# Two-layer transformer with windowed and differential attention, gated convolution and feed-forwards

A Trainium2 kernel in Tile, and a series of changes to it. Each change is traced through the code, then its result is given.

The kernel carries 1,024 prompt tokens and 128 sample tokens, cut into `NB` = 3 blocks of 384 columns, through an attention layer with two groups, a feed-forward layer, a gated convolution, a second feed-forward layer and a final norm. TensorE multiplies float32r high and low parts in `mm3`; VectorE, ScalarE and GpSimd split and scale, VectorE and ScalarE evacuate PSUM, and DMAs on the sync queue load weights and store results. During attention a `Loom` advances generators such as `sample`, `subln` and `token_v` by one step per pair of a projection product, which fixes the order in which the code writes their tiles. In `run` the norms, apart from the last block of the last one, are finished through `self.late`, whose counts go down by one at the end of every `mm3`. Tiles come from tagged pools; Tile derives every semaphore from their accesses and hands a slot on when all accesses of the earlier tile have ended.

## The inputs

The reference program's inputs, by name, type and shape:

~~~text
x_prompt: float32 [1, 1024, 1024]
x_sample: float32 [8, 16, 1024]
cache_a_k: float32 [1, 8, 256, 8, 64]
cache_a_v: float32 [1, 8, 256, 8, 64]
cache_b_k: float32 [1, 8, 256, 4, 2, 64]
cache_b_v: float32 [1, 8, 256, 4, 128]
state_conv: float32 [1, 8, 2, 1024]
norm_mix: float32 [2, 1024]
norm_ffn: float32 [2, 1024]
norm_final: float32 [1024]
w_attn_in: float32 [1, 1024, 3072]
w_attn_out: float32 [1, 1024, 1024]
rel_bias: float32 [1, 8, 257]
lambda_q1: float32 [1, 64]
lambda_k1: float32 [1, 64]
lambda_q2: float32 [1, 64]
lambda_k2: float32 [1, 64]
subln_g: float32 [1, 128]
w_conv_in: float32 [1, 1024, 3072]
conv_w: float32 [1, 3, 1024]
w_conv_out: float32 [1, 1024, 1024]
w_ffn_gate: float32 [2, 1024, 2816]
w_ffn_up: float32 [2, 1024, 2816]
w_ffn_down: float32 [2, 2816, 1024]
~~~

## The kernel

This version passes the check below. Parts that the changes do not touch are left out, as marked.

~~~python
import heapq
import math
from contextlib import ExitStack
import numpy as np
import concourse.bass as bass
import concourse.tile as tile
from concourse import mybir
from concourse.masks import make_identity
F32 = mybir.dt.float32
F32R = mybir.dt.float32r
I32 = mybir.dt.int32
AF = mybir.ActivationFunctionType
ALU = mybir.AluOpType
DRAM = bass.MemoryType.DRAM
PSUM = bass.MemoryType.PSUM
P = 128
D = 1024
SEQ = 1024
DB, DS = 8, 16
NS = DB * DS
T = SEQ + NS
NB = 3
BLK = T // NB
KT = D // P
FF = 2816
FT = FF // P
PAST = 256
HD = 64
NHA, NHB = 8, 4
EPS = 1e-6
NEG = -1e30
LAM_INIT = 0.8 - 0.6 * math.exp(-0.0)
NY = 8
CHUNKS = (4, 4, 4, 4, 2, 4)
PACE = 4.25
LAG = 8
SUMS = 5
DLAG = 16
SLAG = 10
NLAG = 15
ETAG = {"sq": "ot", "ssq": "se", "diag": "pT", "rb": "rb"}
TURN = 6
RBUFS = {"st": 6, "k": 2, "q": 2, "v": 4, "pT": 2, "ot": 2, "kc": 1, "vc": 1, "se": 3, "os": 2, "ks": 1, "qbd": 2, "vn": 1,
         "smask": 1, "bmask": 1, "rb": 3}
GBUFS = ({"bias": 2, "sb": 1, "e": 9}, {"tab": 2, "e": 5})
class Loom:
    def __init__(self):
        self.now, self.n, self.heap = 0, 0, []
    def spawn(self, gen, wait=0):
        self.n += 1
        heapq.heappush(self.heap, (self.now + wait, self.n, gen))
    def step(self):
        self.now += 1
        while self.heap and self.heap[0][0] <= self.now:
            at, n, gen = heapq.heappop(self.heap)
            wait = next(gen, None)
            if wait is not None:
                heapq.heappush(self.heap, (at + wait, n, gen))
    def drain(self):
        while self.heap:
            self.step()
class Banks:
    def __init__(self, tc, name, bufs):
        self.tc, self.name, self.bufs = tc, name, bufs
    def __enter__(self):
        self.stack = ExitStack().__enter__()
        self.pools = {t: self.stack.enter_context(self.tc.tile_pool(name=f"{self.name}{t}", bufs=n, space=PSUM, reuse_waits="tile")) for t, n in self.bufs.items()}
        return self
    def __exit__(self, *a):
        return self.stack.__exit__(*a)
    def tile(self, shape, dt, tag, name):
        return self.pools[tag].tile(shape, dt, tag=tag, name=name)
class K:
    def __init__(self, ctx, tc, i, o):
        self.tc, self.nc, self.i, self.o = tc, tc.nc, i, o
        self.ctx = ctx
        pool = lambda name, bufs, **kw: ctx.enter_context(tc.tile_pool(name=name, bufs=bufs, **kw))
        self.cp = pool("const", 1)
        self.tp = pool("tmp", 2)
        self.dp = pool("scratch", 1, space=DRAM)
        self.n = 0
        self.late = []
    def slot(self, name, shape=(P, T), dt=F32):
        self.n += 1
        return self.yp.tile(list(shape), dt, tag="y", name=f"{name}_{self.n}", bufs=NY)
    def tmp(self, name, shape, dt=F32, bufs=2):
        self.n += 1
        return self.tp.tile(list(shape), dt, tag=name, name=f"{name}_{self.n}", bufs=bufs)
    def get(self, tag, name, shape, dt=F32):
        self.n += 1
        pool, bufs = (self.rp, RBUFS[tag]) if tag in RBUFS else (self.gp, self.gbufs[tag])
        return pool.tile(list(shape), dt, tag=tag, name=f"{name}_{self.n}", bufs=bufs)
    def stage(self, name, dt=F32):
        return self.get("rb" if name == "rb" else "st", name, (P, BLK), dt)
    def early(self, name, dt=F32):
        return self.get(ETAG[name], name, (P, BLK), dt)
    def small(self, name, dt=F32):
        self.n += 1
        return self.bp.tile([P, BLK], dt, tag=name, name=f"{name}_{self.n}", bufs={"rb": 4, "sq": 4, "ssq": 4}.get(name, 2))
    def psum(self, pp, tag, shape=(P, BLK)):
        self.n += 1
        return pp.tile(list(shape), F32, tag=tag, name=f"ps_{tag}_{self.n}")
    def consts(self):
        nc, i, cp = self.nc, self.i, self.cp
        self.ident = cp.tile([P, P], F32, name="ident")
        make_identity(nc, self.ident)
        self.ones = cp.tile([P, P], F32, name="ones")
        nc.vector.memset(self.ones, 1.0)
        self.onesr = cp.tile([P, P], F32R, name="onesr")
        nc.vector.tensor_copy(self.onesr, self.ones)
        self.g = cp.tile([P, 5, KT], F32, name="gains")
        nc.sync.dma_start(self.g, i["gains"])
    def weights(self, src, spare=None):
        nc = self.nc
        self.n += 1
        n = self.n
        raw = self.wp.tile([P, 8, P], F32, tag="wr", name=f"wr_{n}", bufs=2)
        nc.sync.dma_start(raw, src)
        if spare is None:
            hi = self.wp.tile([P, 8, P], F32R, tag="wh", name=f"wh_{n}", bufs=self.wbufs)
            lo = self.wp.tile([P, 8, P], F32R, tag="wl", name=f"wl_{n}", bufs=self.wbufs)
        else:
            hi, lo = spare("wh", (P, 8, P)), spare("wl", (P, 8, P))
        nc.scalar.copy(hi, raw)
        nc.vector.tensor_tensor(lo, raw, hi.bitcast(F32), ALU.subtract)
        return hi, lo
    def mm3(self, ps, pairs, step=None):
        nc = self.nc
        n = len(pairs)
        for j, (wh, wl, xh, xl) in enumerate(pairs):
            nc.tensor.matmul(ps, wh, xh, start=(j == 0), stop=False)
            nc.tensor.matmul(ps, wh, xl, start=False, stop=False)
            nc.tensor.matmul(ps, wl, xh, start=False, stop=(j == n - 1))
            if step is not None:
                step()
        for late in self.late:
            late[0] -= 1
        due = [late for late in self.late if late[0] <= 0]
        self.late = [late for late in self.late if late[0] > 0]
        for late in due:
            late[1]()
    def product(self, ps, w, h, c, step=None):
        self.mm3(ps, [(w[0][:, k, :], w[1][:, k, :], h[k][0][:, c], h[k][1][:, c]) for k in range(KT)], step)
    def begin_norm(self, gi, htile, pp, tag, tmp=None, early=False):
        return {"gi": gi, "h": [None] * KT, "rb": [None] * NB, "acc": [None] * NB, "new": htile, "pp": pp, "tag": tag, "tmp": tmp or self.small, "early": early}
    def norm_tile(self, st, m, b, xb):
        nc = self.nc
        c = slice(b * BLK, (b + 1) * BLK)
        if st["new"] is not None:
            if st["h"][m] is None:
                st["h"][m] = (st["new"]("hh"), st["new"]("hl"))
            hi, lo = st["h"][m]
            gs = self.g[:, st["gi"], m:m + 1]
            if st["early"] and m % 2:
                nc.gpsimd.tensor_scalar(hi[:, c], xb, gs, 1.0, ALU.mult, ALU.mult)
            else:
                nc.scalar.activation(hi[:, c], xb, AF.Copy, scale=gs)
            nc.vector.scalar_tensor_tensor(lo[:, c], xb, gs, hi[:, c].bitcast(F32), ALU.mult, ALU.subtract)
        if not st["early"]:
            self.norm_sum(st, m, b, xb)
    def norm_sum(self, st, m, b, xb):
        nc = self.nc
        tp = st["tmp"]
        sq = tp("sq")
        nc.scalar.activation(sq, xb, AF.Square)
        if st["new"] is None:
            nc.scalar.activation(xb, xb, AF.Copy, scale=self.g[:, st["gi"], m:m + 1])
        if st["acc"][b] is None:
            st["acc"][b] = sq
        else:
            acc = tp("ssq")
            eng = nc.vector if (st["early"] and m > 2) or (st["new"] is None and (m % 2 or m > 5)) else nc.gpsimd
            eng.tensor_tensor(acc, st["acc"][b], sq, ALU.add)
            st["acc"][b] = acc
        if m == KT - 1:
            if st["early"]:
                self.norm_end(st, b)()
            elif st["new"] is not None:
                self.late.append([SUMS, lambda: self.late.append([1, self.norm_end(st, b)])])
            elif b < NB - 1:
                self.late.append([2, lambda: self.late.append([3, self.norm_end(st, b)])])
            else:
                rest = self.norm_end(st, b)
                while self.late:
                    self.late.pop(0)[1]()
                rest()
    def norm_end(self, st, b):
        tp = st["tmp"]
        ps = self.sums(st["pp"], st["tag"], st["acc"][b])
        r = self.rstd(ps[:, :3], D, *[self.tmp(t, (P, 3)) for t in "vty"])
        dg = self.diagonals(r, tp)
        def rest():
            q = self.spread(st["pp"], st["tag"], dg)
            rb = st["rb"][b] = tp("rb")
            self.nc.scalar.copy(rb, q)
            if "then" in st:
                st["then"](b, q, rb)
        return rest
    def sums(self, pp, tag, sq):
        ps = self.psum(pp, tag)
        for j in range(3):
            self.nc.tensor.matmul(ps[:, j:j + 1], sq[:, j * P:(j + 1) * P], self.ones[:, 0:1], start=True, stop=True)
        return ps
    def rstd(self, sums, width, v, t, y):
        ve = self.nc.vector
        ve.tensor_scalar(v, sums, 1.0 / width, EPS, ALU.mult, ALU.add)
        ve.tensor_scalar(t.bitcast(I32), v.bitcast(I32), 1, None, ALU.logical_shift_right)
        ve.tensor_scalar(y.bitcast(I32), t.bitcast(I32), -1.0, float(0x5F3759DF), ALU.mult, ALU.add)
        for _ in range(3):
            ve.scalar_tensor_tensor(t, y, -0.5, y, ALU.mult, ALU.mult)
            ve.tensor_tensor(t, t, v, ALU.mult)
            ve.scalar_tensor_tensor(y, t, 1.5, y, ALU.add, ALU.mult)
        return y
    def diagonals(self, r, tp):
        nc = self.nc
        parts = self.tmp("rp", (P, 2, 3), F32R)
        nc.vector.tensor_copy(parts[:, 0], r)
        nc.vector.tensor_tensor(parts[:, 1], r, parts[:, 0].bitcast(F32), ALU.subtract)
        out = []
        for p in range(2):
            dg = tp("diag", F32R)
            for j in range(3):
                c, by = slice(j * P, (j + 1) * P), parts[:, p, j:j + 1].bitcast(F32)
                if p == 0:
                    nc.scalar.activation(dg[:, c], self.ident, AF.Copy, scale=by)
                else:
                    nc.gpsimd.tensor_scalar(dg[:, c], self.ident, by, 1.0, ALU.mult, ALU.mult)
            out.append(dg)
        return out
    def spread(self, pp, tag, dg):
        ps = self.psum(pp, tag)
        for p in range(2):
            self.nc.tensor.matmul(ps, self.onesr, dg[p], start=(p == 0), stop=(p == 1))
        return ps
    def accumulate(self, pp, x, y, wsrc, last=None, step=None, banks="g", spare=None):
        nc = self.nc
        nk = len(y)
        per = 8 // nk
        cut = [slice(b * BLK, (b + 1) * BLK) for b in range(NB)]
        def one(w, m, b):
            mm = m % per
            ps = self.psum(pp, banks[(m * NB + b) % len(banks)], (P, 512))[:, :BLK]
            self.mm3(ps, [(w[0][:, mm * nk + k, :], w[1][:, mm * nk + k, :], y[k][0][:, cut[b]], y[k][1][:, cut[b]]) for k in range(nk)], step)
            nc.vector.tensor_tensor(x[m][:, cut[b]], ps, x[m][:, cut[b]], ALU.add)
        if spare is None:
            for mg in range(KT // per):
                w = self.weights(wsrc[mg])
                for m in range(mg * per, (mg + 1) * per):
                    for b in range(NB):
                        one(w, m, b)
                        if last is not None:
                            last(m, b)
        else:
            w = [self.weights(wsrc[mg], spare) for mg in range(KT // per)]
            for b in range(NB):
                for m in range(KT):
                    one(w[m // per], m, b)
                    last(m, b)
    def split(self, src):
        nc = self.nc
        hi = self.slot("sh", dt=F32R)
        lo = self.slot("sl", dt=F32R)
        nc.scalar.copy(hi, src)
        nc.vector.tensor_tensor(lo, src, hi.bitcast(F32), ALU.subtract)
        return hi, lo
    def lam(self):
# ... lines 267 to 270 left out
        sm = cp.tile([P, 2], F32, name="lamsm")
# ... lines 272 to 275 left out
        lam = cp.tile([P, 1], F32, name="lam")
# ... lines 277 to 279 left out
        pm = cp.tile([P, 2], F32, name="pm")
        nc.sync.dma_start(pm, i["parity"])
        lc = cp.tile([P, 1], F32, name="lamc")
        nc.vector.tensor_scalar(lc, pm[:, 1:2], lam, pm[:, 0:1], ALU.mult, ALU.add)
        self.lamc = lc
        sg = cp.tile([P, 1], F32, name="sublg")
        nc.sync.dma_start(sg, i["subln"])
        gs = cp.tile([P, 1], F32, name="subls")
        nc.vector.tensor_scalar(gs, sg, 1.0 - LAM_INIT, None, ALU.mult)
        self.gsub = gs
    def tables(self, rb):
        nc, i = self.nc, self.i
        t = [self.get("tab", nm, (P, T)) for nm in ("cos", "sin")]
        self.rot = []
        for b in range(NB):
            c = slice(b * BLK, (b + 1) * BLK)
            for z, nm in zip(t, ("cos", "sin")):
                nc.sync.dma_start(z[:, c], i[nm][:, c])
            nc.vector.tensor_tensor(t[0][:, c], t[0][:, c], rb[b], ALU.mult)
            nc.gpsimd.tensor_tensor(t[1][:, c], t[1][:, c], rb[b], ALU.mult)
            self.rot.append((t[0][:, c], t[1][:, c]))
    def project(self, pp, st, g, ft, loom, order, w, banks=""):
        nc, i = self.nc, self.i
        h = st["h"]
        u = {}
        tag = "e" if banks else "st"
        for n, (kind, b) in enumerate(order):
            if kind not in w:
                w[kind] = self.weights(i["w_in"][12 * g + 4 * kind + ft])
            c = slice(b * BLK, (b + 1) * BLK)
            ps = self.psum(pp, (banks + "g" * len(order))[n], (P, 512))[:, :BLK]
            self.product(ps, w[kind], h, c, loom.step)
            rb = st["rb"][b]
            z = self.get(tag, "z", (P, BLK))
            np_ = BLK if b < 2 else SEQ - 2 * BLK
            if kind == 2:
                nc.vector.tensor_tensor(z, ps, rb, ALU.mult)
                self.out_v(g, ft, b, z)
                loom.spawn(self.token_v(pp, g, u, b, z), 5)
                continue
            if g == 0:
                nc.vector.tensor_tensor(z, ps, rb, ALU.mult)
            else:
                if self.rot is None:
                    self.tables(st["rb"])
                sw = self.get(tag, "sw", (P, BLK))
                for q in range(4):
                    y = (q ^ 1) * 32
                    nc.scalar.copy(sw[q * 32:(q + 1) * 32, :], ps[y:y + 32, :])
                nc.vector.tensor_tensor(z, ps, self.rot[b][0], ALU.mult)
                nc.gpsimd.tensor_tensor(sw, sw, self.rot[b][1], ALU.mult)
                nc.gpsimd.tensor_tensor(z, z, sw, ALU.add)
            hi = self.get("st", "zh", (P, BLK), F32R)
            lo = self.get("st", "zl", (P, BLK), F32R)
            by = 0.125 if kind == 0 else 1.0
            nc.gpsimd.tensor_scalar(hi, z, by, 1.0, ALU.mult, ALU.mult)
            nc.vector.scalar_tensor_tensor(lo, z, by, hi.bitcast(F32), ALU.mult, ALU.subtract)
            pc = slice(b * BLK, b * BLK + np_)
            nc.sync.dma_start(self.qkd[kind][0][g][ft][:, pc], hi[:, :np_].bitcast(F32))
            nc.sync.dma_start(self.qkd[kind][1][g][ft][:, pc], lo[:, :np_].bitcast(F32))
            if kind == 1:
                self.out_k(g, ft, b, z, np_)
            if b == 2:
                zs = z[:, np_:]
                if kind == 1:
                    u["ks"] = self.get("ks", "ks", (P, NS))
                    nc.gpsimd.tensor_scalar(u["ks"], zs, 1.0, 1.0, ALU.mult, ALU.mult)
                else:
                    qb = self.get("qbd", "qbd", (P, DB, 2, DS))
                    nc.gpsimd.memset(qb, 0.0)
                    for half in range(2):
                        d = slice(half * HD, half * HD + HD)
                        nc.scalar.activation(qb[d, :, half, :], zs[d, :].rearrange("p (b t) -> p b t", t=DS), AF.Copy, scale=0.125)
                    u["qb"] = qb
        return u
    def token_v(self, pp, g, u, b, z):
        pt = self.psum(pp, "t", (P, 512))
        for j in range(3):
            self.nc.tensor.transpose(pt[:, j * P:(j + 1) * P], z[:, j * P:(j + 1) * P], self.ident)
        self.split_v(g, u, b, pt)
        return
        yield
    def out_k(self, g, ft, b, z, np_):
        nc, o = self.nc, self.o
        first = SEQ - 512 if g == 0 else 0
        dst = o["akp" if g == 0 else "bkp"][ft]
        self.out_cols(dst, z, b, np_, first)
        if b == 2:
            nc.sync.dma_start(o["aks" if g == 0 else "bks"][ft], z[:, np_:])
    def out_v(self, g, ft, b, z):
        nc, o = self.nc, self.o
        first = SEQ - 512 if g == 0 else 0
        np_ = BLK if b < 2 else SEQ - 2 * BLK
        self.out_cols(o["avp" if g == 0 else "bvp"][ft], z, b, np_, first)
        if b == 2:
            nc.sync.dma_start(o["avs" if g == 0 else "bvs"][ft], z[:, np_:])
    def out_cols(self, dst, z, b, np_, first):
        a = max(first, b * BLK)
        e = b * BLK + np_
        if e > a:
            self.nc.sync.dma_start(dst[:, a - first:e - first], z[:, a - b * BLK:np_])
# ... lines 381 to 400 left out
    def load_k(self, g, h):
        nc = self.nc
        ft, rows = h // 2, slice((h % 2) * HD, (h % 2) * HD + HD)
        ks = self.get("k", "k", (P, SEQ), F32R)
        for p in range(2):
            nc.sync.dma_start(ks[p * HD:(p + 1) * HD, :].bitcast(F32), self.qkd[1][p][g][ft, rows, :])
        return ks
    def load_q(self, q, g, h, c):
        nc = self.nc
        ft, rows = h // 2, slice((h % 2) * HD, (h % 2) * HD + HD)
        for p in range(2):
            for half in range(2):
                nc.sync.dma_start(q[half * HD:(half + 1) * HD, p, :].bitcast(F32), self.qkd[0][p][g][ft, rows, c])
# ... lines 414 to 481 left out
    def split_p(self, pt, parts, zero):
        nc = self.nc
        both = self.get("pT", "pT", (P, 2, 512), F32R)
        if zero is not None:
            nc.gpsimd.memset(both[:, :, zero].bitcast(F32), 0.0)
        for c in parts:
            nc.scalar.copy(both[:, 0, c], pt[:, c])
            nc.vector.tensor_tensor(both[:, 1, c], pt[:, c], both[:, 0, c].bitcast(F32), ALU.subtract)
        return both
    def values_a(self, pp, loom, vs, tiles, ft, hh, gr):
# ... lines 492 to 511 left out
        for x_, fill in enumerate(fills):
# ... lines 513 to 525 left out
            if len(parts) == 2:
                if parts[0].stop == parts[1].start:
                    parts = [slice(parts[0].start, parts[1].stop)]
                else:
                    zero = slice(parts[0].stop, parts[1].start)
            both = self.split_p(pt, parts, zero)
            loom.spawn(out(fill, pos, both, x_ == len(fills) - 1), TURN)
            yield 4 * PACE / len(fills)
    def values_b(self, pp, loom, v, tiles, h, p):
        nc = self.nc
        vh, vl = v
        pv = self.psum(pp, "v", (P, 512))
        def out(kp, both):
            order = (2 * kp, 2 * kp + 1) if kp < p else (2 * kp + 1, 2 * kp)
            for kk, kt in enumerate(order):
                cc = slice(kk * 256, kk * 256 + 256)
                for x_, (w, s) in enumerate(((vh, 0), (vh, 1), (vl, 0))):
                    nc.tensor.matmul(pv[:, :256], w[:, kt, :], both[:, s, cc], start=(kp == 0 and kk == 0 and x_ == 0),
                                     stop=(kp == p and kk == 1 and x_ == 2))
            if kp == p:
                ot = self.get("ot", "ob", (P, 256))
                nc.scalar.copy(ot, pv[:, :256])
                nc.sync.dma_start(self.od[1][h, :, p * 256:(p + 1) * 256], ot)
            return
            yield
        for kp in range(p + 1):
            pt = self.psum(pp, "t", (P, 512))
            blocks = [(2 * kp, 0), (2 * kp, 1), (2 * kp + 1, 0), (2 * kp + 1, 1)] if kp < p else [None, (2 * kp + 1, 1), (2 * kp, 0), (2 * kp, 1)]
            for x_, blk in enumerate(blocks):
                if blk is not None:
                    kt, j = blk
                    nc.tensor.transpose(pt[:, x_ * P:(x_ + 1) * P], tiles[j][:, kt * P:(kt + 1) * P], self.ident)
            both = self.split_p(pt, [slice(0 if kp < p else P, 512)], None if kp < p else slice(0, P))
            loom.spawn(out(kp, both), TURN)
            yield 4 * PACE / (p + 1)
    def sample(self, pp, loom, g, ft, u):
        nc, i = self.nc, self.i
        if g == 0:
            bias = self.get("sb", "sbias", (P, 512))
            nc.sync.dma_start(bias, i["bias_s"][ft])
            nc.gpsimd.tensor_tensor(bias, bias, self.smask, ALU.add)
        else:
            bias = self.smask
        qb = u["qb"].rearrange("p b h t -> p (b h t)")
        for half in range(2):
# ... lines 571 to 573 left out
            nc.sync.dma_start(v, i["cv"][g, ft, half])
            ps = self.psum(pp, "s", (P, 512))
            new, old = (0, P) if half == 0 else (PAST, 0)
            nc.tensor.matmul(ps[:, new:new + P], qb[:, half * P:(half + 1) * P], u["ks"], start=True, stop=True)
            for b in range(4):
                nc.tensor.matmul(ps[b * 32:(b + 1) * 32, old:old + PAST], qb[:, half * P + b * 32:half * P + b * 32 + 32], kT[:, b, :], start=True, stop=True)
            e = self.get("se", "se", (P, 3 * P))
            mx = self.tmp("mx", (P, 1), bufs=8)
            nc.vector.tensor_tensor_reduce(out=e, in0=ps[:, :3 * P], in1=bias[:, half * P:half * P + 3 * P], scale=-1.0,
                                           scalar=3.0e38, op0=ALU.add, op1=ALU.min, accum_out=mx)
            sm = self.tmp("sm", (P, 1), bufs=6)
            nc.scalar.activation(e, e, AF.Exp, bias=mx, scale=-1.0, accum_out=sm)
            rc = self.tmp("rc", (P, 1), bufs=6)
            nc.vector.reciprocal(rc, sm)
            if g == 1:
                nc.vector.tensor_tensor(rc, rc, self.lamc, ALU.mult)
            nc.gpsimd.tensor_scalar(e, e, rc, 1.0, ALU.mult, ALU.mult)
            yield SLAG
            pt = self.psum(pp, "t", (P, 512))[:, :3 * P].rearrange("p (k q) -> p k q", q=P)
            for kt in range(3):
                nc.tensor.transpose(pt[:, kt, :], e[:, kt * P:(kt + 1) * P], self.ident)
            eT = self.get("se", "seT", (P, 3, P))
            nc.scalar.copy(eT, pt)
            wd = 32
            if g == 1:
                ev = eT.rearrange("p k (b m t) -> p k b m t", b=4, m=2)
                aT = self.get("se", "saT", (P, 3, 4, DS))
                for kt in range(3):
                    nc.vector.tensor_tensor(aT[:, kt], ev[:, kt, :, 0, :], ev[:, kt, :, 1, :], ALU.subtract)
                wd = DS
                eT = aT.rearrange("p k b t -> p k (b t)")
            yield TURN
            po = self.psum(pp, "t", (P, 512))
            kn = 0 if half == 0 else 2
            nc.tensor.matmul(po[:, :4 * wd], u["vn"], eT[:, kn, :], start=True, stop=False, skip_group_check=True)
            for b in range(4):
                c = slice(b * wd, (b + 1) * wd)
                for kt in range(2):
                    nc.tensor.matmul(po[:, c], v[:, b, kt, :], eT[:, old // P + kt, c], start=False, stop=(kt == 1), skip_group_check=True)
            os_ = self.get("os", "os", (P, 4, DS))
            if g == 0:
                pv = po[:, :P].rearrange("p (b h t) -> p b h t", b=4, h=2)
                for hh in range(2):
                    d = slice(hh * HD, hh * HD + HD)
                    nc.vector.tensor_copy(os_[d], pv[d, :, hh, :])
            else:
                nc.vector.tensor_copy(os_, po[:, :4 * DS].rearrange("p (b t) -> p b t", t=DS))
            nc.sync.dma_start(self.od[g][ft, :, SEQ + half * 64:SEQ + half * 64 + 64], os_.rearrange("p b t -> p (b t)"))
            yield 8 * PACE - SLAG - TURN
    def subln(self, pp, h):
        nc = self.nc
        for b in range(NB):
            c = slice(b * BLK, (b + 1) * BLK)
            o = self.get("st", "ob", (P, BLK))
            nc.sync.dma_start(o, self.od[1][h][:, c])
            sq = self.get("st", "osq", (P, BLK))
            nc.scalar.activation(sq, o, AF.Square)
            yield NLAG
            ps = self.sums(pp, "t", sq)
            r = self.rstd(ps[:, :3], 2 * HD, *[self.tmp(t, (P, 3)) for t in "vty"])
            dg = self.diagonals(r, self.stage)
            yield DLAG
            q = self.spread(pp, "t", dg)
            nc.vector.scalar_tensor_tensor(o, o, self.gsub, q, ALU.mult, ALU.mult)
            nc.sync.dma_start(self.on[h][:, c], o)
    def attention(self, c):
        nc, i, tc = self.nc, self.i, self.tc
        dp = self.dp
        qk = lambda nm, w: dp.tile([4, P, w], F32, name=nm)
        self.qkd = [[[qk(f"s{kind}{p}{g}", SEQ) for g in range(2)] for p in range(2)] for kind in range(2)]
        self.od = [qk(f"o{g}", T) for g in range(2)]
        self.on = qk("on", T)
# ... lines 646 to 648 left out
        pool = lambda st_, name, **kw: st_.enter_context(tc.tile_pool(name=name, bufs=1, reuse_waits="tile", **kw))
# ... lines 650 to 655 left out
        hp = pool(hst, "h1")
        def new(name):
            self.n += 1
            return hp.tile([P, T], F32R, tag="h", name=f"{name}_{self.n}", bufs=2 * KT)
        st = self.begin_norm(0, new, pp, "t", self.early, early=True)
        self.gp, self.gbufs = pool(group, "attn1", side="right"), GBUFS[1]
        w0 = {}
        for b in range(NB):
            if b < 2:
                w0[1 + b] = self.weights(i["w_in"][12 + 4 * (1 + b)])
            xs = []
            for m in range(KT):
                xb = self.get(("e", "q", "k", "v")[m % 4], "x0", (P, BLK))
                nc.sync.dma_start(xb, i["xT"][m][:, b * BLK:(b + 1) * BLK])
                self.norm_tile(st, m, b, xb)
                xs.append(xb)
            for m in range(KT):
                self.norm_sum(st, m, b, xs[m])
        self.smask = self.get("smask", "smask", (P, 512))
        nc.sync.dma_start(self.smask, i["smask"])
        self.bmask = self.get("bmask", "bmask", (P, 576))
        nc.gpsimd.memset(self.bmask, 0.0)
        nc.gpsimd.memset(self.bmask[0:HD, 512:576], NEG)
        self.lam()
        def switch():
            group.close()
            self.gp, self.gbufs = pool(group, "attn0", side="right"), GBUFS[0]
            return
            yield
        plain = [(kind, b) for kind in (1, 0, 2) for b in range(NB)]
        for g in (1, 0):
            for ft in range(4):
                order = plain
                if g == 1 and ft == 0:
                    order = [(kind, b) for b in range(NB) for kind in (1, 2)] + plain[3:6]
                u = self.project(pp, st, g, ft, loom, order, w0, "ggsssv" if w0 else "")
                w0 = {}
                start = 1
                if g == 0:
                    start = (20, 15, 8, 1)[ft]
                    if ft == 0:
                        loom.spawn(switch(), 20)
                loom.spawn(self.attend(pp, loom, g, ft, u), start)
                loom.spawn(self.sample(pp, loom, g, ft, u), start + 3)
# ... lines 700 to 704 left out
        for m in range(KT):
            x.append(xp.tile([P, T], F32, tag=f"x{m}", name=f"x_{m}"))
        self.yp = pool(c, "y")
        def heads(src, which):
            out = []
            for h in which:
                hi, lo = self.slot("oh", dt=F32R), self.slot("ol", dt=F32R)
                for b in range(NB):
                    cc = slice(b * BLK, (b + 1) * BLK)
                    t = self.get("st", "o", (P, BLK))
                    nc.sync.dma_start(t, src[h][:, cc])
                    nc.scalar.copy(hi[:, cc], t)
                    nc.vector.tensor_tensor(lo[:, cc], t, hi[:, cc].bitcast(F32), ALU.subtract)
                out.append((hi, lo))
            return out
        y0 = heads(self.on, (0, 1))
# ... lines 721 to 732 left out
    def ffn(self, pp, li, x, st, last, spare=None):
# ... lines 734 to 736 left out
        for c, nk in enumerate(CHUNKS):
            fts = range(f0, f0 + nk)
            f0 += nk
            end = f0 == FT
            ys = []
            for f in fts:
                wg = self.weights(i["w_gu"][li, f, 0])
                wu = self.weights(i["w_gu"][li, f, 1])
                yh = self.slot("yh", dt=F32R)
                yl = self.slot("yl", dt=F32R)
                made = []
                for b in range(NB):
                    cs = slice(b * BLK, (b + 1) * BLK)
                    for w in (wg, wu):
                        made.append(self.psum(pp, "g"))
                        self.product(made[-1], w, h, cs)
                    if f > 0:
                        self.gate(made, yh, yl, b, st["rb"][b])
                if f == 0:
                    for b in range(NB):
                        self.gate(made, yh, yl, b, st["rb"][b])
                ys.append((yh, yl))
            self.accumulate(pp, x, ys, i["w_down"][li][c], last if end else None, spare=spare if end else None)
    def gate(self, made, yh, yl, b, rb):
        nc = self.nc
        cs = slice(b * BLK, (b + 1) * BLK)
        pg, pu = made[2 * b:2 * b + 2]
        tg = self.small("tg")
        nc.vector.tensor_tensor(tg, pg, rb, ALU.mult)
        nc.scalar.activation(tg, tg, AF.Silu)
        tu = self.small("tu")
        nc.vector.tensor_tensor(tu, pu, rb, ALU.mult)
        nc.vector.tensor_tensor(tu, tg, tu, ALU.mult)
        nc.scalar.copy(yh[:, cs], tu)
        nc.vector.tensor_tensor(yl[:, cs], tu, yh[:, cs].bitcast(F32), ALU.subtract)
    def conv(self, pp, x, st, last):
        nc, i, o = self.nc, self.i, self.o
        W = SEQ + 2
        SW = DS + 2
        h, rb = st["h"], st["rb"]
        tok = lambda z: z.rearrange("p (b t) -> p b t", t=DS)
        cuts = [slice(b * BLK, (b + 1) * BLK) for b in range(NB)]
        fts = 0
        for nk, wsrc in ((2, i["w_cout"][z]) for z in range(4)):
            ys = []
            for f in range(fts, fts + nk):
                def product(kind, b):
                    ps = self.psum(pp, "g")
                    self.product(ps, w[kind], h, cuts[b])
                    return ps
                cc = self.slot("cc")
                w = {}
                w[1] = self.weights(i["w_cin"][8 + f])
                if f == 0:
                    w[2] = self.weights(i["w_cin"][16 + f])
                first = [product(kind, b) for kind in (1, 2) for b in range(NB)] if f == 0 else None
                for b in range(NB):
                    nc.vector.tensor_tensor(cc[:, cuts[b]], first[b] if first else product(1, b), rb[b], ALU.mult)
                if f > 0:
                    w[2] = self.weights(i["w_cin"][16 + f])
                xi = self.slot("xi", (P, W + DB * SW))
                xp = xi[:, :W]
                xs = xi[:, W:].rearrange("p (b t) -> p b t", t=SW)
                nc.gpsimd.memset(xp[:, 0:2], 0.0)
                nc.sync.dma_start(xs[:, :, 0:2], i["cstate"][f])
                for b in range(NB):
                    nc.vector.tensor_tensor(cc[:, cuts[b]], first[NB + b] if first else product(2, b), cc[:, cuts[b]], ALU.mult)
                    a = b * BLK
                    n = BLK if b < 2 else SEQ - a
                    nc.gpsimd.tensor_tensor(xp[:, 2 + a:2 + a + n], cc[:, a:a + n], rb[b][:, :n], ALU.mult)
                    if b == 2:
                        nc.gpsimd.tensor_tensor(xs[:, :, 2:], tok(cc[:, SEQ:]), tok(rb[b][:, n:]), ALU.mult)
                nc.sync.dma_start(o["cp"][f], xp[:, SEQ:SEQ + 2])
                nc.sync.dma_start(o["cs"][f], xs[:, :, DS:DS + 2])
                cv = cc
                cvs = tok(cv[:, SEQ:])
                tap = [self.cw[:, j, f:f + 1] for j in range(3)]
                nc.gpsimd.tensor_scalar(cv[:, :SEQ], xp[:, 2:], tap[2], 1.0, ALU.mult, ALU.mult)
                nc.gpsimd.tensor_scalar(cvs, xs[:, :, 2:], tap[2], 1.0, ALU.mult, ALU.mult)
                for j in (1, 0):
                    nc.vector.scalar_tensor_tensor(cv[:, :SEQ], xp[:, j:j + SEQ], tap[j], cv[:, :SEQ], ALU.mult, ALU.add)
                    nc.vector.scalar_tensor_tensor(cvs, xs[:, :, j:j + DS], tap[j], cvs, ALU.mult, ALU.add)
                for b in range(NB):
                    nc.gpsimd.tensor_tensor(cv[:, cuts[b]], cv[:, cuts[b]], rb[b], ALU.mult)
                w[0] = self.weights(i["w_cin"][f])
                for b in range(NB):
                    nc.vector.tensor_tensor(cv[:, cuts[b]], product(0, b), cv[:, cuts[b]], ALU.mult)
                ys.append(self.split(cv))
            fts += nk
            self.accumulate(pp, x, ys, wsrc, last if fts == KT else None)
    def run(self):
# ... lines 828 to 831 left out
        with ExitStack() as c:
            pool = lambda name, **kw: c.enter_context(tc.tile_pool(name=name, bufs=1, side="right", reuse_waits="tile", **kw))
            self.wp = pool("w2")
            self.wbufs = 3
            self.bp = pool("blk")
            hp = pool("h2")
            pp = c.enter_context(Banks(tc, "ps2", {"g": 6, "n": 2}))
            col = lambda t, b: t[:, b * BLK:(b + 1) * BLK]
            def new(name, shape=(P, T)):
                self.n += 1
                return hp.tile(list(shape), F32R, tag="h", name=f"{name}_{self.n}", bufs=2 * KT)
            self.cw = self.tmp("convw", (P, 3, KT), bufs=1)
            nc.sync.dma_start(self.cw, i["convw"])
            st1 = self.begin_norm(1, new, pp, "n")
            self.accumulate(pp, x, y, i["w_ao"][1], lambda m, b: self.norm_tile(st1, m, b, col(x[m], b)))
            st2 = self.begin_norm(2, new, pp, "n")
            self.ffn(pp, 0, x, st1, lambda m, b: self.norm_tile(st2, m, b, col(x[m], b)))
            st3 = self.begin_norm(3, new, pp, "n")
            self.conv(pp, x, st2, lambda m, b: self.norm_tile(st3, m, b, col(x[m], b)))
            st4 = self.begin_norm(4, None, pp, "n")
            def final(b, q, rb):
                for m in (5, 0, 6, 1, 7, 2, 3, 4):
                    xb = col(x[m], b)
                    if m > 4:
                        nc.gpsimd.tensor_tensor(xb, xb, rb, ALU.mult)
                    else:
                        nc.vector.tensor_tensor(xb, xb, q, ALU.mult)
                    nc.sync.dma_start(col(o["yT"][m], b), xb)
            st4["then"] = final
            last = lambda m, b: self.norm_tile(st4, m, b, col(x[m], b))
            self.ffn(pp, 1, x, st3, last, new)
def layouts(inp):
    a = {k: np.asarray(v) for k, v in inp.items()}
    c = np.ascontiguousarray
    cat = np.concatenate
    d = {}
    x = cat([a["x_prompt"].reshape(SEQ, D), a["x_sample"].reshape(NS, D)], 0)
    d["xT"] = c(x.T).reshape(KT, P, T)
    col = lambda v: v.reshape(KT, P).T
    d["gains"] = c(np.stack([col(a["norm_mix"][0]), col(a["norm_ffn"][0]), col(a["norm_mix"][1]), col(a["norm_ffn"][1]), col(a["norm_final"])], 1))
    d["convw"] = c(np.stack([col(a["conv_w"][0, j]) for j in range(3)], 1))
    w = a["w_attn_in"][0]
    d["w_in"] = c(w.reshape(KT, P, 24, P).transpose(2, 1, 0, 3))
    def acc(wm, nk):
        k = wm.shape[0] // P
        per = 8 // nk
        z = wm.reshape(k // nk, nk, P, KT // per, per, P)
        return c(z.transpose(0, 3, 2, 4, 1, 5)).reshape(k // nk, KT // per, P, 8, P)
    d["w_ao"] = acc(a["w_attn_out"][0], 2)
    d["w_cout"] = acc(a["w_conv_out"][0], 2)
    d["w_cin"] = c(a["w_conv_in"][0].reshape(KT, P, 24, P).transpose(2, 1, 0, 3))
    gu = np.stack([a["w_ffn_gate"], a["w_ffn_up"]], 1)
    d["w_gu"] = c(gu.reshape(2, 2, KT, P, FT, P).transpose(0, 4, 1, 3, 2, 5))
# ... lines 885 to 888 left out
    def rel(off, nq, nk):
        return tab[:, np.clip(off + np.arange(nq)[:, None] - np.arange(nk)[None, :], -128, 128) + 128]
    d["bias_p"] = c(rel(512, P, 640))
    old, new = rel(PAST, DS, PAST), rel(0, DS, DS)
    rows = lambda z: z.reshape(4, 1, 2, DS, -1).repeat(4, 1).reshape(4, P, -1)
    old, new = rows(old), rows(np.tile(new, (1, 1, DB)))
    d["bias_s"] = c(cat([new[:, :, :P], old, new[:, :, :P]], 2))
    off = np.where(np.arange(P)[:, None] // 32 == np.arange(P)[None, :] // DS, 0.0, NEG).astype(np.float32)
    m = np.full((P, P), NEG, np.float32)
    sm = [m.copy(), m.copy()]
    sm[0][:, :64] = off[:, :64]
    sm[1][:, 64:] = off[:, :64]
# ... lines 901 to 905 left out
    pos = cat([np.arange(SEQ), np.tile(PAST + np.arange(DS), DB)]).astype(np.float32)
    inv = (np.float32(10000.0) ** (-np.arange(32, dtype=np.float32) / np.float32(32))).astype(np.float32)
    ang = (pos[None, :] * inv[:, None]).astype(np.float32)
    d["cos"] = c(np.tile(np.cos(ang), (4, 1)).astype(np.float32))
# ... lines 910 to 917 left out
OUTS = {
# ... lines 919 to 935 left out
def kernel(**inputs):
# ... lines 937 to 942 left out
    for name, a in d.items():
        arrays[f"in_{name}"] = a
        i[name] = nc.dram_tensor(f"in_{name}", a.shape, mybir.dt.from_np(a.dtype), kind="ExternalInput").ap()
    for name, shape in OUTS.items():
        o[name] = nc.dram_tensor(f"out_{name}", shape, F32, kind="ExternalOutput").ap()
# ... lines 948 to 954 left out
~~~

## The check

Each version is built for the chip and then run in the instruction-level simulator with its race detector on. The run must end, and the outputs must be finite and agree with the reference within bounds. A version can fail by a data race (a PSUM bank conflict among them), a semaphore race, a deadlock, NaN or inf, wrong values, a read of memory that it has not written, or a refusal by the build. The simulator fills memory that was never written with NaN and refuses most reads of bytes that still belong to an earlier tile. Tile gives a tile its slot at its first write; tiles of one tag take their slots in the order in which the code first writes them, while other ready work may be reordered; a deadlock over slots is found when the kernel is built.

## Change 1, to the kernel above

~~~diff
--- before.py
+++ after.py
@@ -93,7 +93,7 @@
     def stage(self, name, dt=F32):
         return self.get("rb" if name == "rb" else "st", name, (P, BLK), dt)
     def early(self, name, dt=F32):
-        return self.get(ETAG[name], name, (P, BLK), dt)
+        return self.get({"sq": "ot", "ssq": "se", "diag": "pT", "rb": "rb"}[name], name, (P, BLK), dt)
     def small(self, name, dt=F32):
         self.n += 1
         return self.bp.tile([P, BLK], dt, tag=name, name=f"{name}_{self.n}", bufs={"rb": 4, "sq": 4, "ssq": 4}.get(name, 2))
@@ -163,8 +163,6 @@
         tp = st["tmp"]
         sq = tp("sq")
         nc.scalar.activation(sq, xb, AF.Square)
-        if st["new"] is None:
-            nc.scalar.activation(xb, xb, AF.Copy, scale=self.g[:, st["gi"], m:m + 1])
         if st["acc"][b] is None:
             st["acc"][b] = sq
         else:
~~~

The change writes the `ETAG` dictionary out inside `early` and removes from `norm_sum` the Copy that scales `xb` by the gain when `st["new"]` is None. Two things are to be checked: whether the inlined dictionary gives each early tile the same tag as `ETAG`, and whether `final` stores to `yT` a value that carries the gain column 4 of `self.g`.

`ETAG` maps `sq`, `ssq`, `diag` and `rb` to `ot`, `se`, `pT` and `rb`. The literal in `early` has the same four pairs, and `RBUFS` still gives those tags 2, 3, 2 and 3 slots. The early tiles keep their tags.

`final` stores `yT` after one multiplication of `xb`: by `rb` for m of 5, 6 and 7, by `q` for the other five. `rb` is a copy of `q`, and `q` spreads the result of `rstd`, which depends on the sum of squares alone. In the printed code a gain from `self.g` can enter a norm at two places. `norm_tile` uses `gs` only under `if st["new"] is not None:`, and `st4` comes from `self.begin_norm(4, None, pp, "n")`, so it skips that branch. The other line is the Copy with `scale=self.g[:, st["gi"], m:m + 1]`, which the diff deletes.

Column 4 of `self.g`, filled from `norm_final`, no longer reaches the last norm. Every column of `yT`, prompt and sample alike, leaves without its gain, while the key, value and convolution-state stores lie before this norm and are unaffected.

Verdict: it gives wrong values.

Result: the version gave wrong values.

~~~text
output 0 (1, 1024, 1024): relative error 6.488e-01 (under 2e-2 is asked for); farthest at (0, 407, 273): -5.075344562530518 for -14.408120155334473
output 1 (8, 16, 1024): relative error 6.488e-01 (under 2e-2 is asked for); farthest at (0, 2, 167): -4.642159938812256 for -13.030670166015625
output 2 (1, 1, 512, 8, 64): relative error 5.949e-07 (under 2e-2 is asked for); farthest at (0, 0, 425, 0, 37): 2.1626248359680176 for 2.1626181602478027
output 3 (1, 1, 512, 8, 64): relative error 5.966e-07 (under 2e-2 is asked for); farthest at (0, 0, 416, 0, 35): -3.6317827701568604 for -3.631789207458496
output 4 (1, 1, 1024, 4, 2, 64): relative error 5.998e-07 (under 2e-2 is asked for); farthest at (0, 0, 628, 2, 0, 38): -2.8640799522399902 for -2.8640735149383545
[cut]
~~~

## Change 2, to the kernel above

This one passes the check and is taken as given; a later change starts from it.

~~~diff
--- before.py
+++ after.py
@@ -34,11 +34,6 @@
 CHUNKS = (4, 4, 4, 4, 2, 4)
 PACE = 4.25
 LAG = 8
-SUMS = 5
-DLAG = 16
-SLAG = 10
-NLAG = 15
-ETAG = {"sq": "ot", "ssq": "se", "diag": "pT", "rb": "rb"}
 TURN = 6
 RBUFS = {"st": 6, "k": 2, "q": 2, "v": 4, "pT": 2, "ot": 2, "kc": 1, "vc": 1, "se": 3, "os": 2, "ks": 1, "qbd": 2, "vn": 1,
          "smask": 1, "bmask": 1, "rb": 3}
@@ -93,7 +88,7 @@
     def stage(self, name, dt=F32):
         return self.get("rb" if name == "rb" else "st", name, (P, BLK), dt)
     def early(self, name, dt=F32):
-        return self.get(ETAG[name], name, (P, BLK), dt)
+        return self.get({"sq": "ot", "ssq": "se", "diag": "pT", "rb": "rb"}[name], name, (P, BLK), dt)
     def small(self, name, dt=F32):
         self.n += 1
         return self.bp.tile([P, BLK], dt, tag=name, name=f"{name}_{self.n}", bufs={"rb": 4, "sq": 4, "ssq": 4}.get(name, 2))
@@ -163,20 +158,18 @@
         tp = st["tmp"]
         sq = tp("sq")
         nc.scalar.activation(sq, xb, AF.Square)
-        if st["new"] is None:
-            nc.scalar.activation(xb, xb, AF.Copy, scale=self.g[:, st["gi"], m:m + 1])
         if st["acc"][b] is None:
             st["acc"][b] = sq
         else:
             acc = tp("ssq")
-            eng = nc.vector if (st["early"] and m > 2) or (st["new"] is None and (m % 2 or m > 5)) else nc.gpsimd
+            eng = nc.vector if (st["early"] and m % 3) or (st["new"] is None and (m % 2 or m > 5)) else nc.gpsimd
             eng.tensor_tensor(acc, st["acc"][b], sq, ALU.add)
             st["acc"][b] = acc
         if m == KT - 1:
             if st["early"]:
                 self.norm_end(st, b)()
             elif st["new"] is not None:
-                self.late.append([SUMS, lambda: self.late.append([1, self.norm_end(st, b)])])
+                self.late.append([2, lambda: self.late.append([1, self.norm_end(st, b)])])
             elif b < NB - 1:
                 self.late.append([2, lambda: self.late.append([3, self.norm_end(st, b)])])
             else:
@@ -588,7 +581,7 @@
             if g == 1:
                 nc.vector.tensor_tensor(rc, rc, self.lamc, ALU.mult)
             nc.gpsimd.tensor_scalar(e, e, rc, 1.0, ALU.mult, ALU.mult)
-            yield SLAG
+            yield LAG
             pt = self.psum(pp, "t", (P, 512))[:, :3 * P].rearrange("p (k q) -> p k q", q=P)
             for kt in range(3):
                 nc.tensor.transpose(pt[:, kt, :], e[:, kt * P:(kt + 1) * P], self.ident)
@@ -619,7 +612,7 @@
             else:
                 nc.vector.tensor_copy(os_, po[:, :4 * DS].rearrange("p (b t) -> p b t", t=DS))
             nc.sync.dma_start(self.od[g][ft, :, SEQ + half * 64:SEQ + half * 64 + 64], os_.rearrange("p b t -> p (b t)"))
-            yield 8 * PACE - SLAG - TURN
+            yield 8 * PACE - LAG - TURN
     def subln(self, pp, h):
         nc = self.nc
         for b in range(NB):
@@ -628,11 +621,11 @@
             nc.sync.dma_start(o, self.od[1][h][:, c])
             sq = self.get("st", "osq", (P, BLK))
             nc.scalar.activation(sq, o, AF.Square)
-            yield NLAG
+            yield 11
             ps = self.sums(pp, "t", sq)
             r = self.rstd(ps[:, :3], 2 * HD, *[self.tmp(t, (P, 3)) for t in "vty"])
             dg = self.diagonals(r, self.stage)
-            yield DLAG
+            yield 16
             q = self.spread(pp, "t", dg)
             nc.vector.scalar_tensor_tensor(o, o, self.gsub, q, ALU.mult, ALU.mult)
             nc.sync.dma_start(self.on[h][:, c], o)
@@ -662,7 +655,7 @@
         w0 = {}
         for b in range(NB):
             if b < 2:
-                w0[1 + b] = self.weights(i["w_in"][12 + 4 * (1 + b)])
+                w0[1 - b] = self.weights(i["w_in"][12 + 4 * (1 - b)])
             xs = []
             for m in range(KT):
                 xb = self.get(("e", "q", "k", "v")[m % 4], "x0", (P, BLK))
@@ -687,7 +680,7 @@
             for ft in range(4):
                 order = plain
                 if g == 1 and ft == 0:
-                    order = [(kind, b) for b in range(NB) for kind in (1, 2)] + plain[3:6]
+                    order = [(kind, b) for b in range(NB) for kind in (1, 0)] + plain[6:]
                 u = self.project(pp, st, g, ft, loom, order, w0, "ggsssv" if w0 else "")
                 w0 = {}
                 start = 1
@@ -800,7 +793,7 @@
                 nc.gpsimd.memset(xp[:, 0:2], 0.0)
                 nc.sync.dma_start(xs[:, :, 0:2], i["cstate"][f])
                 for b in range(NB):
-                    nc.vector.tensor_tensor(cc[:, cuts[b]], first[NB + b] if first else product(2, b), cc[:, cuts[b]], ALU.mult)
+                    nc.vector.tensor_tensor(cc[:, cuts[b]], product(2, b), cc[:, cuts[b]], ALU.mult)
                     a = b * BLK
                     n = BLK if b < 2 else SEQ - a
                     nc.gpsimd.tensor_tensor(xp[:, 2 + a:2 + a + n], cc[:, a:a + n], rb[b][:, :n], ALU.mult)
@@ -850,12 +843,14 @@
             self.conv(pp, x, st2, lambda m, b: self.norm_tile(st3, m, b, col(x[m], b)))
             st4 = self.begin_norm(4, None, pp, "n")
             def final(b, q, rb):
-                for m in (5, 0, 6, 1, 7, 2, 3, 4):
+                for m in (6, 7, 0, 1, 2, 3, 4, 5):
                     xb = col(x[m], b)
-                    if m > 4:
+                    g = self.g[:, 4, m:m + 1]
+                    if m > 5:
+                        nc.gpsimd.tensor_scalar(xb, xb, g, 1.0, ALU.mult, ALU.mult)
                         nc.gpsimd.tensor_tensor(xb, xb, rb, ALU.mult)
                     else:
-                        nc.vector.tensor_tensor(xb, xb, q, ALU.mult)
+                        nc.vector.scalar_tensor_tensor(xb, xb, g, q, ALU.mult, ALU.mult)
                     nc.sync.dma_start(col(o["yT"][m], b), xb)
             st4["then"] = final
             last = lambda m, b: self.norm_tile(st4, m, b, col(x[m], b))
~~~

## Change 3, on top of change 2

~~~diff
--- before.py
+++ after.py
@@ -34,6 +34,11 @@
 CHUNKS = (4, 4, 4, 4, 2, 4)
 PACE = 4.25
 LAG = 8
+SUMS = 5
+DLAG = 16
+SLAG = 10
+NLAG = 15
+ETAG = {"sq": "ot", "ssq": "se", "diag": "pT", "rb": "rb"}
 TURN = 6
 RBUFS = {"st": 6, "k": 2, "q": 2, "v": 4, "pT": 2, "ot": 2, "kc": 1, "vc": 1, "se": 3, "os": 2, "ks": 1, "qbd": 2, "vn": 1,
          "smask": 1, "bmask": 1, "rb": 3}
@@ -737,31 +742,23 @@
                 wu = self.weights(i["w_gu"][li, f, 1])
                 yh = self.slot("yh", dt=F32R)
                 yl = self.slot("yl", dt=F32R)
-                made = []
                 for b in range(NB):
                     cs = slice(b * BLK, (b + 1) * BLK)
-                    for w in (wg, wu):
-                        made.append(self.psum(pp, "g"))
-                        self.product(made[-1], w, h, cs)
-                    if f > 0:
-                        self.gate(made, yh, yl, b, st["rb"][b])
-                if f == 0:
-                    for b in range(NB):
-                        self.gate(made, yh, yl, b, st["rb"][b])
+                    pg = self.psum(pp, "g")
+                    self.product(pg, wg, h, cs)
+                    pu = self.psum(pp, "g")
+                    self.product(pu, wu, h, cs)
+                    rb = st["rb"][b]
+                    tg = self.small("tg")
+                    nc.vector.tensor_tensor(tg, pg, rb, ALU.mult)
+                    nc.scalar.activation(tg, tg, AF.Silu)
+                    tu = self.small("tu")
+                    nc.vector.tensor_tensor(tu, pu, rb, ALU.mult)
+                    nc.vector.tensor_tensor(tu, tg, tu, ALU.mult)
+                    nc.scalar.copy(yh[:, cs], tu)
+                    nc.vector.tensor_tensor(yl[:, cs], tu, yh[:, cs].bitcast(F32), ALU.subtract)
                 ys.append((yh, yl))
             self.accumulate(pp, x, ys, i["w_down"][li][c], last if end else None, spare=spare if end else None)
-    def gate(self, made, yh, yl, b, rb):
-        nc = self.nc
-        cs = slice(b * BLK, (b + 1) * BLK)
-        pg, pu = made[2 * b:2 * b + 2]
-        tg = self.small("tg")
-        nc.vector.tensor_tensor(tg, pg, rb, ALU.mult)
-        nc.scalar.activation(tg, tg, AF.Silu)
-        tu = self.small("tu")
-        nc.vector.tensor_tensor(tu, pu, rb, ALU.mult)
-        nc.vector.tensor_tensor(tu, tg, tu, ALU.mult)
-        nc.scalar.copy(yh[:, cs], tu)
-        nc.vector.tensor_tensor(yl[:, cs], tu, yh[:, cs].bitcast(F32), ALU.subtract)
     def conv(self, pp, x, st, last):
         nc, i, o = self.nc, self.i, self.o
         W = SEQ + 2
@@ -780,13 +777,9 @@
                 cc = self.slot("cc")
                 w = {}
                 w[1] = self.weights(i["w_cin"][8 + f])
-                if f == 0:
-                    w[2] = self.weights(i["w_cin"][16 + f])
-                first = [product(kind, b) for kind in (1, 2) for b in range(NB)] if f == 0 else None
                 for b in range(NB):
-                    nc.vector.tensor_tensor(cc[:, cuts[b]], first[b] if first else product(1, b), rb[b], ALU.mult)
-                if f > 0:
-                    w[2] = self.weights(i["w_cin"][16 + f])
+                    nc.vector.tensor_tensor(cc[:, cuts[b]], product(1, b), rb[b], ALU.mult)
+                w[2] = self.weights(i["w_cin"][16 + f])
                 xi = self.slot("xi", (P, W + DB * SW))
                 xp = xi[:, :W]
                 xs = xi[:, W:].rearrange("p (b t) -> p b t", t=SW)
~~~

The change inlines `gate` in `ffn` so that each block is gated right after its two products, drops the batched first products in `conv`, and restores five constants. Two things are to be checked: whether `st["rb"][b]` is already set by the `late` queue when `ffn` and `conv` first read it, and whether the `g` banks and `small` slots are released in the new order.

In the version it starts from, `norm_sum` queues `norm_end` with count 2 and `rest` with count 1. For m = 7 the three blocks are queued after their own `one` calls, so the block 2 product already runs `norm_end` for block 0. The next three products then run `rest` for blocks 0, 1 and 2. `ffn` reads `st["rb"][b]` after 2, 4 and 6 products. `conv` evaluates `product(1, b)` before the argument `rb[b]`, so it reads after 1, 2 and 3 products. Each entry is set.

In `ffn`, `pg` and `pu` are written and last read within one pass of `b`: two live `g` tiles against six slots. `tg` and `tu` also end in that pass, one live tile each against two. `conv` evacuates each product before it issues the next.

`diag` has two slots, and block 1's pair is written ahead of block 0's `spread` in the code. That pair waits for `spread`, which needs only block 0's pair and one of two `n` banks, freed by `rstd`. No wait leads back.

Verdict: it passes the check.

Result: the version passed the check.

## Change 4, on top of change 3

~~~diff
--- before.py
+++ after.py
@@ -34,11 +34,6 @@
 CHUNKS = (4, 4, 4, 4, 2, 4)
 PACE = 4.25
 LAG = 8
-SUMS = 5
-DLAG = 16
-SLAG = 10
-NLAG = 15
-ETAG = {"sq": "ot", "ssq": "se", "diag": "pT", "rb": "rb"}
 TURN = 6
 RBUFS = {"st": 6, "k": 2, "q": 2, "v": 4, "pT": 2, "ot": 2, "kc": 1, "vc": 1, "se": 3, "os": 2, "ks": 1, "qbd": 2, "vn": 1,
          "smask": 1, "bmask": 1, "rb": 3}
@@ -96,7 +91,7 @@
         return self.get({"sq": "ot", "ssq": "se", "diag": "pT", "rb": "rb"}[name], name, (P, BLK), dt)
     def small(self, name, dt=F32):
         self.n += 1
-        return self.bp.tile([P, BLK], dt, tag=name, name=f"{name}_{self.n}", bufs={"rb": 4, "sq": 4, "ssq": 4}.get(name, 2))
+        return self.bp.tile([P, BLK], dt, tag=name, name=f"{name}_{self.n}", bufs={"rb": 4, "sq": 3, "ssq": 4}.get(name, 2))
     def psum(self, pp, tag, shape=(P, BLK)):
         self.n += 1
         return pp.tile(list(shape), F32, tag=tag, name=f"ps_{tag}_{self.n}")
~~~

The change removes five module constants and lowers the `sq` slot count in `small` from 4 to 3. Two things are to be checked: whether no remaining line reads `SUMS`, `DLAG`, `SLAG`, `NLAG` or `ETAG`, and whether three `sq` slots suffice while `acc` holds the first square of each of the `NB` blocks and `norm_sum` writes the next one.

In the version it starts from, `norm_sum` queues with a literal 2, `sample` yields `LAG`, `subln` yields 11 and 16, and `early` holds its own dictionary. No printed line reads the five names.

The first `accumulate` in `run` has no `spare`, so its loops run over m outside and b inside, and each `last(m, b)` reaches `norm_sum` with `self.small`. At m = 0 the three blocks each write a `sq` tile and keep it as `st["acc"][b]`, with no addition. Those three tiles fill the three slots.

At m = 1, b = 0, the Square needs a fourth `sq` slot. Block 0's first square is released by `eng.tensor_tensor(acc, st["acc"][b], sq, ALU.add)`, which also reads this fourth tile, not yet written. The first squares of blocks 1 and 2 are released by additions that need later `sq` tiles, and tiles of one tag are first written in code order. The fourth square waits for a release, and all three releases wait for the fourth square or its successors. Four slots are needed at once against three, and the build cannot order the work.

Verdict: it deadlocks.

Result: the version deadlocked.

~~~text
DeadlockException: Deadlock detected!
Tile sq_2021_8789 (needed by I-8790, InstActivation from kernel.py::160) is waiting for a slot of tag 'sq' of pool 'blk' (bufs=3); all of that tag's slots are held by sq_2013_8751, sq_2015_8763, sq_2017_8775.
Tile ps_g_2143_9398 (needed by I-9399, InstMatmult from kernel.py::126) is waiting for a slot of tag 'g' of pool 'ps2g' (bufs=6); all of that tag's slots are held by ps_g_2107_9135, ps_g_2117_9195, ps_g_2129_9263, ps_g_2132_9293, ps_g_2135_9326, ps_g_2136_9351.
Tile wh_2156_9580 (needed by I-9582, InstTensorCopy from kernel.py::119) is waiting for a slot of tag 'wh' of pool 'w2' (bufs=3); all of that tag's slots are held by wh_2139_9386, wh_2140_9392, wh_2155_9574.
[cut]
~~~

## Change 5, to the kernel above

~~~diff
--- before.py
+++ after.py
@@ -169,14 +169,14 @@
             st["acc"][b] = sq
         else:
             acc = tp("ssq")
-            eng = nc.vector if (st["early"] and m > 2) or (st["new"] is None and (m % 2 or m > 5)) else nc.gpsimd
+            eng = nc.vector if (st["early"] and m % 3) or (st["new"] is None and (m % 2 or m > 5)) else nc.gpsimd
             eng.tensor_tensor(acc, st["acc"][b], sq, ALU.add)
             st["acc"][b] = acc
         if m == KT - 1:
             if st["early"]:
                 self.norm_end(st, b)()
             elif st["new"] is not None:
-                self.late.append([SUMS, lambda: self.late.append([1, self.norm_end(st, b)])])
+                self.late.append([2, lambda: self.late.append([1, self.norm_end(st, b)])])
             elif b < NB - 1:
                 self.late.append([2, lambda: self.late.append([3, self.norm_end(st, b)])])
             else:
~~~

The change selects the engine of the early `ssq` additions by `m % 3` instead of `m > 2`, and shortens the first delay of the queued `norm_end` from `SUMS` to 2. Two things are to be checked: whether the `ssq` chain stays ordered and within its `se` slots across both engines, and whether the earlier `norm_end` and its `rest` find their `n` banks and `diag` slots free.

For the early norm, additions for m of 1, 2, 4, 5 and 7 now run on VectorE and those for 3 and 6 on GpSimd. Each reads `st["acc"][b]`, which the first Square wrote for m = 1 and the previous addition wrote for the rest, so Tile makes it wait whichever engine wrote it. The early loop finishes one block's `norm_sum` calls before the next block's. From m = 2 on, the old and the new `ssq` are live at an addition, two of three `se` slots, and at m = 1 two squares fill the two `ot` slots, then both end.

In `run`, the count of 2 lets the m = 7, block 2 product run block 0's `norm_end`. The next product runs `norm_end` for block 1, then `rest` for block 0. Two `n` banks serve this: block 0's sums end with the first `rstd` line, block 1's sums take one bank, block 0's `spread` the other. Block 1's `diag` pair waits for that `spread`, which needs only block 0's finished pair, so nothing waits in a circle. `rb` is complete after three products, while `ffn` and `conv` issue six at `f == 0` before reading it.

Verdict: it passes the check.

Result: the version passed the check.
